# A change to a kernel

A Trainium2 kernel in raw Bass. Each change is traced through the code before it is run; then its result is given, and at the end why.

## The inputs

From the reference program:

~~~python
D_MODEL = 1024
BATCH = 1
SEQ = 256
DEPTH = 2
N_MIXERS = 2
EPS = 1e-6
GLA_HEADS = 4
GLA_DK = D_MODEL // 2 // GLA_HEADS
GLA_DV = D_MODEL // GLA_HEADS
GLA_GATE_RANK = 16
GLA_GATE_NORM = 16.0
GLA_CHUNK = 64
GLA_IN = 2 * GLA_HEADS * GLA_DK + 2 * GLA_HEADS * GLA_DV + GLA_GATE_RANK
MOBA_HEADS = 8
MOBA_HD = D_MODEL // MOBA_HEADS
MOBA_BLOCK = 256
MOBA_TOPK = 3
MOBA_QCHUNK = 64
MOBA_IN = 3 * MOBA_HEADS * MOBA_HD
ROPE_THETA = 10000.0
D_FF = 4 * D_MODEL
N_GLA_LAYERS = (DEPTH + 1) // 2
N_MOBA_LAYERS = DEPTH // 2
kernel_name = "hybrid_gla_moba_adaln_trunk"
_drawn_inputs = setup_inputs
def setup_inputs(seed: int = 0) -> dict:
    key = jax.random.key(seed)
    ks = jax.random.split(key, 20)
    D = D_MODEL
    nrm = lambda k, shape, fan_in: jax.random.normal(k, shape, jnp.float32) * (fan_in ** -0.5)
    x = jax.random.normal(ks[0], (BATCH, SEQ, D), jnp.float32)
    c = jax.random.normal(ks[1], (BATCH, D), jnp.float32)
    positions = jnp.broadcast_to(jnp.arange(SEQ, dtype=jnp.int32), (BATCH, SEQ))
    return {
        "x": x,
        "c": c,
        "positions": positions,
        "ada_w": nrm(ks[2], (DEPTH, D, 6 * D), D),
        "ada_b": 0.01 * jax.random.normal(ks[3], (DEPTH, 6 * D), jnp.float32),
        "norm_mix_g": 1.0 + 0.05 * jax.random.normal(ks[4], (DEPTH, D), jnp.float32),
        "norm_mlp_g": 1.0 + 0.05 * jax.random.normal(ks[5], (DEPTH, D), jnp.float32),
        "gla_w_in": nrm(ks[6], (N_GLA_LAYERS, D, GLA_IN), D),
        "gla_w_gate_up": nrm(ks[7], (N_GLA_LAYERS, GLA_GATE_RANK, GLA_HEADS * GLA_DK), GLA_GATE_RANK),
        "gla_b_gate": 0.01 * jax.random.normal(ks[8], (N_GLA_LAYERS, GLA_HEADS * GLA_DK), jnp.float32),
        "gla_onorm_g": 1.0 + 0.05 * jax.random.normal(ks[9], (N_GLA_LAYERS, GLA_DV), jnp.float32),
        "gla_w_out": nrm(ks[10], (N_GLA_LAYERS, GLA_HEADS * GLA_DV, D), GLA_HEADS * GLA_DV),
        "moba_w_in": nrm(ks[11], (N_MOBA_LAYERS, D, MOBA_IN), D),
        "moba_q_norm_g": 1.0 + 0.05 * jax.random.normal(ks[12], (N_MOBA_LAYERS, MOBA_HD), jnp.float32),
        "moba_k_norm_g": 1.0 + 0.05 * jax.random.normal(ks[13], (N_MOBA_LAYERS, MOBA_HD), jnp.float32),
        "moba_w_out": nrm(ks[14], (N_MOBA_LAYERS, MOBA_HEADS * MOBA_HD, D), MOBA_HEADS * MOBA_HD),
        "mlp_w1": nrm(ks[15], (DEPTH, D, D_FF), D),
        "mlp_w2": nrm(ks[16], (DEPTH, D_FF, D), D_FF),
    }
def setup_inputs(seed=0):
    import zlib
    import numpy as np
    out = dict(_drawn_inputs(seed))
    spreads = {}
    factors = {'gla_b_gate': 8.0, 'moba_q_norm_g': 8.0, 'moba_k_norm_g': 8.0}
    for name, (base, spread) in spreads.items():
        noise = np.random.default_rng([zlib.crc32(name.encode()), seed]).standard_normal(out[name].shape)
        drawn = base * np.exp(spread * noise) if base else spread * noise
        out[name] = __import__('jax').numpy.asarray(drawn.astype(out[name].dtype))
    for name, factor in factors.items():
        out[name] = (out[name] * factor).astype(out[name].dtype)
    return out
~~~

## The kernel

This version passes the check below. Parts that the changes do not touch are left out, as marked.

~~~python
from contextlib import ExitStack
import concourse.bass as bass
from concourse import mybir
F32 = mybir.dt.float32
F32R = mybir.dt.float32r
I32 = mybir.dt.int32
ALU = mybir.AluOpType
ACT = mybir.ActivationFunctionType
X_AXIS = mybir.AxisListType.X
P = 128
TB = 2
COLS = 512
# ... lines 13 to 19 left out
MAGIC = 1.5 * 2.0 ** 23
TWO_PI = (6.28125, 0.0019350051879882812, 3.019916050561733e-07)
def trunk_kernel(nc, x_d, c_d, pos_d, ada_w, ada_b, mix_g, mlp_g, gla_in, gla_up, gla_bg, gla_og,
                 gla_out, moba_in, moba_qg, moba_kg, moba_out, w1_d, w2_d, eye_d, keep_d, amask_d,
                 restart_d, invf_d, out_d):
    DEPTH, D = mix_g.shape
# ... lines 26 to 32 left out
    HD = moba_qg.shape[1]
    MH = D // HD
    NJ = w1_d.shape[2] // COLS
# ... lines 36 to 44 left out
    with ctx:
        def sb(name, shape, dt=F32):
            return ctx.enter_context(nc.sbuf_tensor(name, shape, dt))
        def sem(name):
            return ctx.enter_context(nc.semaphore(name))
# ... lines 50 to 53 left out
        ada_acc = sb("ada_acc", [P, ADA_ACC, COLS])
        x = sb("x", [P, TB, D])
# ... lines 56 to 59 left out
        gates = sb("gates", [P, 2, D])
# ... lines 61 to 63 left out
        rows = sb("rows", [P, P])
# ... lines 65 to 67 left out
        stat = sb("stat", [P, 192])
# ... lines 69 to 75 left out
        pos_i = sb("pos_i", [P, TB], I32)
        K1 = 1024
        ARENA = 14 * K1 + 512
        arena = sb("arena", [P, ARENA])
# ... lines 80 to 90 left out
        xn = area(0, TB, D)
        hT = area(2 * K1, KC, SEQ)
        relu = area(4 * K1, TB, COLS)
        sq = area(5 * K1, HC, SEQ)
        g_v = area(0, TB, D)
        silu_r = area(2 * K1, TB, D)
        g_tok = area(4 * K1, 2, TB, COLS)
        o_tok = area(4 * K1, TB, D)
# ... lines 99 to 110 left out
        b_tok = area(0, TB, COLS)
        b_t = area(1 * K1, TB, COLS)
        b_u = area(2 * K1, TB, COLS)
        b_r = area(3 * K1, TB, COLS)
        b_kT = area(4 * K1, MH, SEQ)
        b_qT = area(6 * K1, MH, SEQ)
        b_v = area(8 * K1, TB, D)
        b_sq = area(11 * K1 + 512, TB, COLS)
# ... lines 119 to 121 left out
        r_w = area(7 * K1, 8, TB * P)
        c_rows = area(2 * K1, P)[0:KC]
        ada_pre = [area((4 + 2 * i) * K1, KC // 2, COLS) for i in range(4)]
        ada_row = [area(13 * K1, 2, COLS)[0:97], area(10 * K1, 2, COLS)[0:97]]
        ps = ctx.enter_context(nc.psum_tensor("ps", [P, 8, COLS], F32))
# ... lines 127 to 132 left out
        tab_in, con_in, gb_in = sem("tab_in"), sem("con_in"), sem("gb_in")
# ... lines 134 to 151 left out
        in_out = sem("in_out")
# ... lines 153 to 155 left out
        dve_step, act_step = sem("dve_step"), sem("act_step")
        oT_ok = sem("oT_ok")
        z_p, kT_p, qT_p, kt_p, att_p, u_p, o_p, glr_p = (sem("z_p"), sem("kT_p"), sem("qT_p"), sem("kt_p"),
                                                         sem("att_p"), sem("u_p"), sem("o_p"), sem("glr_p"))
        glr_ok, z_ok, ez_ok, G_ok, eG_ok, kd_ok, qd_ok = (sem("glr_ok"), sem("z_ok"), sem("ez_ok"), sem("G_ok"),
                                                          sem("eG_ok"), sem("kd_ok"), sem("qd_ok"))
        kt_ok, zero_ok, att_ok, st_ok, oss_ok, or0_ok = (sem("kt_ok"), sem("zero_ok"), sem("att_ok"), sem("st_ok"),
                                                         sem("oss_ok"), sem("or0_ok"))
        on_ok, ot_ok = sem("on_ok"), sem("ot_ok")
        tok_used = sem("tok_used")
        bss_ok, br0_ok, rot_ok, rT_p, rT_ok = (sem("bss_ok"), sem("br0_ok"), sem("rot_ok"), sem("rT_p"),
                                               sem("rT_ok"))
        s_p, mx_ok, ex_ok, pn_ok, pT_p, pT_ok = (sem("s_p"), sem("mx_ok"), sem("ex_ok"), sem("pn_ok"),
                                                 sem("pT_p"), sem("pT_ok"))
        C_MIX, C_MLP = 0, DEPTH * KC
        C_BG = C_MLP + DEPTH * KC
# ... lines 172 to 179 left out
        A_NORM, A_OUT = [0, 8, 16, 28], [4, 24]
# ... lines 181 to 193 left out
        def ada_part(b, half):
            l, n = b // 12, b % 12
            src = ada_w[l, half * 4 * P:(half + 1) * 4 * P, n * COLS:(n + 1) * COLS]
            return src.rearrange("(k p) n -> p k n", p=P)
        @block.gpsimd
        def _(pool):
# ... lines 200 to 202 left out
            def load(l, n, half):
                src = ada_w[l, half * 4 * P:(half + 1) * 4 * P, bass.ds(n * COLS, COLS)]
                nc.gpsimd.dma_start(ada_raw[:, half], src.rearrange("(k p) n -> p k n", p=P)
# ... lines 206 to 219 left out
        def _(sp):
# ... lines 221 to 227 left out
            def load_piece(m, slot, src):
# ... lines 229 to 231 left out
                if src.shape[1] == COLS:
                    dst = dst.rearrange("p u (k n) -> p (u k) n", k=2)
                sp.dma_start(dst, src.rearrange("(k p) n -> p k n", p=P)).then_inc(raw_in[slot], 16)
# ... lines 235 to 240 left out
            def vec(at, n, src):
                sp.dma_start(rows[at:at + n, :], src).then_inc(vec_in, 16)
# ... lines 243 to 245 left out
            for l in range(DEPTH):
                for s in range(2):
                    vec(C_AB + (2 * l + s) * 2 * KC, 2 * KC,
                        ada_b[l, 3 * s * D:(3 * s + 2) * D].rearrange("(k p) -> k p", p=P))
            def constants():
# ... lines 251 to 257 left out
                sp.dma_start(onorm[:, :], gla_og.to_broadcast([P, DV])).then_inc(con_in, 16)
                sp.dma_start(restart.rearrange("p a b -> p (a b)"), restart_d.to_broadcast([P, GH * SEQ])
                             ).then_inc(con_in, 16)
                gate_biases(0)
            def gate_biases(l):
                for s in range(2):
                    sp.dma_start(gates[:, s], ada_b[l:l + 1, (3 * s + 2) * D:(3 * s + 3) * D].to_broadcast([P, D])
                                 ).then_inc(gb_in, 16)
            def rotary_in():
                sp.wait_ge(x_new, 2)
                with nc.allow_non_contiguous_dma(reason="256 numbers"):
                    sp.dma_start(pos_i[:, :], pos_d[0, :].rearrange("(b p) -> p b", p=P)).then_inc(tab_in, 16)
                sp.dma_start(r_w[:, 7, 0:HD // 2], invf_d.to_broadcast([P, HD // 2])).then_inc(tab_in, 16)
                sp.dma_start(r_w[:, 6, 0:HD], moba_qg.to_broadcast([P, HD])).then_inc(tab_in, 16)
                sp.dma_start(r_w[:, 6, HD:2 * HD], moba_kg.to_broadcast([P, HD])).then_inc(tab_in, 16)
# ... lines 273 to 319 left out
        def _(pe):
# ... lines 321 to 325 left out
            def project(u0, banks, a_wait=None, side={}):
                for u in range(4):
                    pe.wait_ge(lo_made, u0 + u + 1)
                    if a_wait is not None:
                        pe.wait_ge(a_ok, a_wait + u + 1)
                    for k in range(2):
                        for tb in range(TB):
                            z = three(ps[:, banks[tb], :], a_hi[:, 2 * u + k, tile(tb)],
                                      a_lo[:, 2 * u + k, tile(tb)], u, slice(k * COLS, (k + 1) * COLS),
                                      u == 0 and k == 0, u == 3 and k == 1)
                    z.then_inc(unit_used, 1)
                    if u in side:
                        side[u]()
            def project_tiles(u0, banks, a_wait=None, side={}, y_done=False):
                for tb in range(TB):
                    for u in range(4):
                        if tb == 0:
                            pe.wait_ge(lo_made, u0 + u + 1)
                        if a_wait is not None:
                            pe.wait_ge(a_ok, a_wait + 4 * tb + u + 1)
                        for k in range(2):
                            z = three(ps[:, banks[tb], :], a_hi[:, 2 * u + k, tile(tb)], a_lo[:, 2 * u + k, tile(tb)],
                                      u, slice(k * COLS, (k + 1) * COLS), u == 0 and k == 0, u == 3 and k == 1)
# ... lines 349 to 354 left out
            def fin_mods(v, bank):
                b0 = 12 * (v // 2) + 6 * (v % 2)
                pe.wait_ge(ada_mac, 8 * (ada_turn(b0 + 3) + 1))
                for i in range(4):
                    for q in range(4):
                        z = mm(ps[:, bank, 4 * i + q:4 * i + q + 1],
                               ada_acc[:, acc_slot(b0 + i), q * P:(q + 1) * P], ones[:, 0:1], start=True, stop=True)
                z.then_inc(mod_T, 1)
# ... lines 363 to 376 left out
            def ada_cols(i, bank, c0=0):
                pe.wait_ge(row_ok, i + 1)
                for q in range(4):
                    z = mm(ps[:, bank, c0 + q:c0 + q + 1], ada_row[i // 4][:, i % 2, q * P:(q + 1) * P],
                           ones[0:97, 0:1], start=True, stop=True)
                z.then_inc(col_T, 1)
# ... lines 383 to 394 left out
            def first_norm():
# ... lines 396 to 400 left out
                tr(ps[:, 5, 0:N_ROWS], rows[0:N_ROWS, :], eye[0:N_ROWS, 0:N_ROWS]).then_inc(vec_T, 1)
                ada_cols(0, 4)
# ... lines 403 to 407 left out
                ada_cols(1, 5)
            def out_project(l):
                v = 2 * l + 1
                def turn():
                    pe.wait_ge(a_ok, A_OUT[l] + 4)
# ... lines 413 to 419 stand in the diff
                base, m0 = mlp_base[l], l * NJ
                def turn(j, first=False):
                    pe.wait_ge(relu_ok, 2 * (m0 + j) + 2)
# ... lines 423 to 430 left out
                def down(u0, j, first):
                    for u in range(4):
                        pe.wait_ge(lo_made, u0 + u + 1)
                        if u % 2 == 0:
                            pe.wait_ge(m_ok, 2 * (m0 + j) + u // 2 + 1)
                        for tb in range(TB):
                            for h in range(2):
                                z = three(ps[:, y_bank(1, h, tb), :], m_hi[:, u, tile(tb)], m_lo[:, u, tile(tb)],
                                          u, slice(h * COLS, (h + 1) * COLS), first and u == 0, False)
# ... lines 440 to 444 left out
                project(base + 4, (0, 1), None, {1: lambda: turn(0, first=True)})
                down(base + 8, 0, True)
                with pe.Fori(1, NJ - 1) as j:
                    pe.wait_ge(relu_ok, 2 * j + 2 * m0 + 2)
                    project(8 * j + base + 4, (0, 1), None, {1: lambda: turn(j)})
                    down(8 * j + base + 8, j, False)
                j, u0 = NJ - 1, base + 4 * (2 * NJ - 1)
                turn(j)
                for i in range(2):
                    fin_gate(12 * l + 10 + i, i)
                for tb in range(TB):
                    for u in range(4):
                        if tb == 0:
                            pe.wait_ge(lo_made, u0 + u + 1)
                            if u % 2 == 0:
                                pe.wait_ge(m_ok, 2 * (m0 + j) + u // 2 + 1)
                        for h in range(2):
                            z = three(ps[:, y_bank(1, h, tb), :], m_hi[:, u, tile(tb)], m_lo[:, u, tile(tb)],
                                      u, slice(h * COLS, (h + 1) * COLS), False, u == 3)
# ... lines 464 to 467 left out
                        if l + 1 < DEPTH and (tb, u) == (0, 3):
                            fin_mods(v + 1, 2)
# ... lines 470 to 473 left out
            def gla():
# ... lines 475 to 546 left out
                def second_mods():
                    for i in range(2, 4):
                        for half in range(2):
                            ada_rows(ADA_FIRST[i], half, 4 + i)
                        ada_cols(i, 4 + i)
                sides = [{1: second_mods, 3: glr},
# ... lines 553 to 558 left out
                for n in range(6):
# ... lines 560 to 563 left out
                    project(mix_base[0] + 4 * n, (in_bank(n, 0), in_bank(n, 1)), 0 if n == 0 else None, sides[n])
# ... lines 565 to 569 left out
            def moba():
                def gate1():
# ... lines 572 to 574 left out
                def rows(i, half):
                    if i == 0:
                        pe.wait_ge(set_up, 3)
                    elif half == 0:
                        ada_cols(3 + i, 1, 4 * (i - 1))
                    ada_rows(18 + i, half, 0)
                def turn_rot(n):
                    pe.wait_ge(rot_ok, n + 1)
                    if n == 0:
                        pe.wait_ge(gate_ok, 6)
                    if n > 0:
                        pe.wait_ge(rT_ok, n)
                    for h in range(4):
                        for tb in range(TB):
                            z = tr(ps[:, 2 + h // 2, (h % 2) * SEQ + tb * P:(h % 2) * SEQ + (tb + 1) * P],
                                   b_r[:, tb, h * HD:(h + 1) * HD], eye[:, :])
                    z.then_inc(rT_p, 1)
# ... lines 592 to 607 left out
                def values(h):
                    pe.wait_ge(pT_ok, h + 1)
                    o = ps[:, 4 + h // 2, (h % 2) * SEQ:(h % 2 + 1) * SEQ]
                    mm(o, b_v[:, 0, h * HD:(h + 1) * HD], b_pT[:, h % 4, 0:SEQ], start=True, stop=True)
                    z = mm(o[:, P:2 * P], b_v[:, 1, h * HD:(h + 1) * HD], b_pT[:, h % 4, SEQ:3 * P],
# ... lines 613 to 623 stand in the diff
                    else:
                        pe.wait_ge(x_new, 3 + n)
                    u0, banks = mix_base[1] + 4 * n, (in_bank(n, 0), in_bank(n, 1))
                    if n == 0:
                        project_tiles(u0, banks, A_NORM[2], {(0, 3): lambda: turn_norm(2, 1)})
                    else:
                        project(u0, banks, None, sides[n])
# ... lines 631 to 653 left out
        def _(act):
            A = nc.scalar.activation
            steps = [0]
            def link(ins):
                steps[0] += 1
                ins.then_inc(act_step, 1)
                act.wait_ge(act_step, steps[0])
# ... lines 661 to 668 left out
            def squares(v, tb):
# ... lines 670 to 675 left out
                A(xn[:, tb], x[:, tb], ACT.Square, accum_out=stat[:, S_SS + i:S_SS + i + 1]).then_inc(ss_ok, 1)
                act.wait_ge(ss_ok, i + 1)
                A(stat[:, S_LN + i:S_LN + i + 1], stat[:, S_SS + i:S_SS + i + 1], ACT.Ln, scale=1.0 / D,
                  bias=eps[:, :]).then_inc(ln_ok, 1)
                act.wait_ge(ln_ok, i + 1)
                A(stat[:, S_R0 + i:S_R0 + i + 1], stat[:, S_LN + i:S_LN + i + 1], ACT.Exp, scale=-0.5
# ... lines 682 to 694 left out
            def ada_out(i):
                act.wait_ge(ada_pe, 2 * i + 2)
                if i >= 2:
                    act.wait_ge(col_T, i - 1)
                A(ada_row[i // 4][:, i % 2], ps[0:97, 6 + i % 2 if i < 4 else 0, :], ACT.Copy).then_inc(row_ok, 1)
            def first_norm():
                ada_out(0)
                for tb in range(TB):
                    squares(0, tb)
                ada_out(1)
# ... lines 705 to 707 left out
                for i in range(2, 4):
                    ada_out(i)
# ... lines 710 to 712 left out
            def norm(v):
                u0 = (mix_base, mlp_base)[v % 2][v // 2]
                hi_at(u0)
                squares(v, 0)
                hi_at(u0 + 1)
                hi_at(u0 + 2)
                modulate(v, tile(0), N_PAIRS[v])
                hi_at(u0 + 3)
# ... lines 721 to 726 left out
            def read_in(l, n, dst, func=ACT.Copy):
                act.wait_ge(unit_used, mix_base[l] + 4 * n + 4)
                for tb in range(TB):
                    A(dst[tb], ps[:, in_bank(n, tb), :], func).then_inc(in_out, 1)
            def gla():
# ... lines 732 to 734 left out
                def softplus():
                    act.wait_ge(z_ok, 1)
                    link(A(g_t, g_t, ACT.Exp))
# ... lines 738 to 748 left out
                def o_squares(pair):
                    act.wait_ge(o_p, pair + 1)
                    for tb in range(TB):
                        for h in (2 * pair, 2 * pair + 1):
                            j = S_O + 4 * tb + h
                            A(o_tok[:, tb, h * DV:(h + 1) * DV],
                              ps[:, 2 * pair + tb, (h % 2) * DV:(h % 2 + 1) * DV],
                              ACT.Square, accum_out=stat[:, j:j + 1]).then_inc(oss_ok, 1)
                def o_root():
                    act.wait_ge(oss_ok, 8)
                    link(A(stat[:, S_O + 8:S_O + 16], stat[:, S_O:S_O + 8], ACT.Ln, scale=1.0 / DV, bias=eps[:, :]))
                    A(stat[:, S_O + 16:S_O + 24], stat[:, S_O + 8:S_O + 16], ACT.Exp, scale=-0.5).then_inc(or0_ok, 1)
                def silu_set():
                    nc.scalar.preload_act_table_set(SETS_SILU_SIN)
                def ln_exp_set():
                    nc.scalar.preload_act_table_set(SETS_LN_EXP)
                def k_in():
                    read_in(0, 0, [g_tok[:, 0, tb] for tb in range(TB)])
                    glr()
                tasks = {
                    (1, 3): [k_in],
                    (2, 0): [softplus],
                    (2, 3): [lambda: read_in(0, 1, [g_tok[:, 1, tb] for tb in range(TB)]), decays],
                    (3, 2): [tail],
                    (3, 3): [lambda: read_in(0, 2, [g_v[:, tb, 0:COLS] for tb in range(TB)])],
                    (4, 3): [lambda: read_in(0, 3, [g_v[:, tb, COLS:D] for tb in range(TB)])],
                    (5, 2): [lambda: o_squares(0)],
# ... lines 776 to 783 stand in the diff
                        hi_at(mix_base[0] + 4 * n + u)
# ... lines 785 to 790 stand in the diff
                        act.wait_ge(tok_used, n)
                        act.wait_ge(rot_ok, n)
                    read_in(1, n, [b_tok[:, tb] for tb in range(TB)])
                    act.wait_ge(in_out, 12 + 2 * n + 2)
                    for tb in range(TB):
                        for h in range(4):
                            j = S_O + 4 * tb + h
                            z = A(b_sq[:, tb, h * HD:(h + 1) * HD], b_tok[:, tb, h * HD:(h + 1) * HD],
                                  ACT.Square, accum_out=stat[:, j:j + 1])
                    z.then_inc(bss_ok, 1)
                    act.wait_ge(bss_ok, n + 1)
                    link(A(stat[:, S_O + 8:S_O + 16], stat[:, S_O:S_O + 8], ACT.Ln, scale=1.0 / HD, bias=eps[:, :]))
                    A(stat[:, S_O + 16:S_O + 24], stat[:, S_O + 8:S_O + 16], ACT.Exp, scale=-0.5).then_inc(br0_ok, 1)
# ... lines 804 to 808 left out
                              ps[:, 2 + i, :].rearrange("p (h t) -> p h t", h=2), ACT.Copy)
                    z.then_inc(rT_ok, 1)
                def read_v(half):
# ... lines 812 to 822 stand in the diff
                        for t in tasks.get((n, u), []):
                            t()
                def exps(h):
                    act.wait_ge(mx_ok, 2 * h + 2)
                    for i, (a, b) in enumerate(((0, P), (P, 3 * P))):
                        j = S_MX + 6 * h + i
                        z = A(b_p[:, h % 4, a:b], b_p[:, h % 4, a:b], ACT.Exp, scale=-1.0, bias=stat[:, j:j + 1],
                              accum_out=stat[:, j + 2:j + 3])
# ... lines 831 to 845 left out
            def mlp(l):
# ... lines 847 to 858 left out
                def step(u0, round_, j, first=False, more=True, relu_more=True):
                    for c in range(4):
                        hi(u0 + c, c, round_)
                        if c == 1:
                            square(j, first)
                    if relu_more:
                        relus(j + 1, u0)
                    if more:
                        for c in range(4):
                            hi(u0 + 4 + c, 4 + c, round_)
# ... lines 869 to 875 left out
                j = NJ - 2
                step(base + 8 * NJ - 8, base // 8 + NJ - 1, j, more=False)
                for c in range(4):
# ... lines 879 to 886 stand in the diff
                n = TB * HD // 2
                A(r_w[:, 4:6, 0:n], r_w[:, 2:4, 0:n], ACT.Sin).then_inc(sc_ok, 1)
                nc.scalar.preload_act_table_set(SETS_LN_EXP)
            nc.scalar.preload_act_table_set(SETS_SILU_SIN)
            act.wait_ge(c_T, 1)
            A(c_act[:, :], ps[:, 4, 0:KC], ACT.Silu).then_inc(c_ok, 1)
# ... lines 893 to 905 left out
        def _(dve):
            V = nc.vector
            steps = [0]
            def link(ins):
                steps[0] += 1
                ins.then_inc(dve_step, 1)
                dve.wait_ge(dve_step, steps[0])
# ... lines 913 to 918 left out
            def ada(b, half, acc=None):
                acc = ada_acc[:, acc_slot(b)] if acc is None else acc
                t = ada_turn(b)
                dve.wait_ge(ada_sw_in[half], 16 * (b - 3))
                raw = ada_raw[:, half]
                for k in range(4):
                    w, s = raw[:, k], c_act[:, 4 * half + k:4 * half + k + 1]
                    if half == 0 and k == 0:
                        z = V.tensor_scalar(acc, w, s, None, ALU.mult)
                    else:
                        dve.wait_ge(ada_mac, 8 * t + 4 * half + k)
                        z = V.scalar_tensor_tensor(acc, w, s, acc, op0=ALU.mult, op1=ALU.add)
                    z.then_inc(ada_mac, 1)
            def first_mods(i, b, bank):
# ... lines 933 to 936 left out
                V.tensor_tensor(m, ps[:, bank, 0:4], cols[:, at:at + 4], ALU.add).then_inc(mod_red, 1)
                if vec == 1:
                    dve.wait_ge(mod_red, i + 1)
                    g = C_MIX + h.start
                    V.scalar_tensor_tensor(m, m, 1.0, cols[:, g:g + 4], op0=ALU.add, op1=ALU.mult
                                           ).then_inc(mod_ok, 1)
            def mods(v, bank):
                l, s = v // 2, v % 2
                if v == 3:
                    dve.wait_ge(col_T, 8)
                else:
                    dve.wait_ge(mod_T, v)
                at = C_AB + (4 * l + 2 * s) * KC
                V.tensor_tensor(modc[:, l, 2 * s:2 * s + 2].rearrange("p a k -> p (a k)"), ps[:, bank, 0:2 * KC],
                                cols[:, at:at + 2 * KC], ALU.add).then_inc(mod_red, 1)
                dve.wait_ge(mod_red, 4 + v)
                g = (C_MLP if s else C_MIX) + l * KC
                m = modc[:, l, 2 * s + 1]
                V.scalar_tensor_tensor(m, m, 1.0, cols[:, g:g + KC], op0=ALU.add, op1=ALU.mult
                                       ).then_inc(mod_ok, 1)
            def gate(i, bank):
                dve.wait_ge(gb_in, 32 * (i // 4 + 1))
                dve.wait_ge(gate_p, i + 1)
                g = gates[:, (i % 4) // 2, (i % 2) * COLS:(i % 2 + 1) * COLS]
                V.tensor_tensor(g, ps[:, bank, :], g, ALU.add).then_inc(gate_ok, 1)
            def newton(r, v, b, r0):
                link(V.tensor_tensor(b, v, r0, ALU.mult))
                link(V.tensor_tensor(b, b, r0, ALU.mult))
                link(V.tensor_scalar(b, b, -0.5, 1.5, ALU.mult, ALU.add))
                link(V.tensor_tensor(r, r0, b, ALU.mult))
            def scaled(v, tb):
                i = 2 * v + tb
                dve.wait_ge(ss_ok, i + 1)
                ss, r0, ms, b = [stat[:, a + i:a + i + 1] for a in (S_SS, S_R0, S_V, S_B)]
                link(V.tensor_scalar(ms, ss, 1.0 / D, EPS, ALU.mult, ALU.add))
                dve.wait_ge(r0_ok, i + 1)
                link(V.scalar_tensor_tensor(b, r0, ms, r0, op0=ALU.mult, op1=ALU.mult))
                link(V.tensor_scalar(b, b, -0.5, 1.5, ALU.mult, ALU.add))
                V.tensor_scalar(xn[:, tb], x[:, tb], r0, b, ALU.mult, ALU.mult).then_inc(xn_ok, 1)
            def modulate(v, ts, i0, a0, quarters=range(4), after=None):
                l, s = v // 2, v % 2
                dve.wait_ge(mod_ok, 2 + v if v else 1 + quarters[0] // 2)
                def odd(q):
# ... lines 980 to 982 left out
                    V.tensor_scalar(hT[:, k, ts], ps[:, bank, at + ts.start:at + ts.stop],
                                    modc[:, l, 2 * s + 1, k:k + 1], modc[:, l, 2 * s, k:k + 1],
                                    ALU.mult, ALU.add).then_inc(hD_ok, 1)
# ... lines 986 to 1006 left out
            def norm(v):
                l, s = v // 2, v % 2
                u0 = (mix_base, mlp_base)[s][l]
                lo_at(u0)
                scaled(v, 0)
                lo_at(u0 + 1)
                lo_at(u0 + 2)
                modulate(v, tile(0), N_PAIRS[v], A_NORM[v])
                dve.wait_ge(unit_used, u0)
                for half in ((1,) if s else (0, 1)):
                    residual(1 - s, 1 - s, half, 1, half == 1)
                lo_at(u0 + 3)
                scaled(v, 1)
                modulate(v, tile(1), N_PAIRS[v] + 4, A_NORM[v] + 4)
            def a_low(i, q, src, ts):
                dve.wait_ge(ahi_ok, i + 1)
                V.tensor_tensor(a_lo[:, 2 * q:2 * q + 2, ts], src, a_hi[:, 2 * q:2 * q + 2, ts].bitcast(F32),
                                ALU.subtract).then_inc(a_ok, 1)
            def o_low(l, qs=range(4)):
                for q in qs:
                    a_low(A_OUT[l] + q, q, ps[:, 4 + q, :].rearrange("p (c t) -> p c t", c=2), slice(0, SEQ))
            def residual(mlp_, s, half, tb, last):
                cs = slice(half * COLS, (half + 1) * COLS)
                t = xn[:, tb, cs]
                link(V.tensor_tensor(t, ps[:, y_bank(mlp_, half, tb), :], gates[:, s, cs], ALU.mult))
                z = V.tensor_tensor(x[:, tb, cs], x[:, tb, cs], t, ALU.add)
                if last:
                    z.then_inc(x_new, 1)
# ... lines 1035 to 1042 stand in the diff
                    residual(0, 0, 0, tb, False)
                dve.wait_ge(y_ok, 2 * l + 1)
                residual(0, 0, 1, 0, True)
            def gla():
                def logits():
                    dve.wait_ge(z_p, 1)
                    for h in range(GH):
                        z = V.tensor_scalar(g_z[:, h], ps[:, h // 2, (h % 2) * SEQ:(h % 2 + 1) * SEQ],
                                            cols[:, C_BG + h:C_BG + h + 1], None, ALU.add)
                    link(z)
                    V.scalar_tensor_tensor(g_t, g_z, -1.0, g_z, op0=ALU.mult, op1=ALU.min).then_inc(z_ok, 1)
                def cumulate():
                    dve.wait_ge(ez_ok, 1)
                    dve.wait_ge(con_in, 64)
                    link(V.scalar_tensor_tensor(g_z, g_z, 0.0, g_t, op0=ALU.min, op1=ALU.subtract))
                    flat = "p h t -> p (h t)"
                    link(V.tensor_tensor_scan(g_s.rearrange(flat), restart.rearrange("p a b -> p (a b)"),
                                              g_z.rearrange(flat), 0.0, ALU.mult, ALU.add))
                    G = g_s.rearrange("p h (c i) -> p (h c) i", i=L)
                    V.tensor_tensor(g_t.rearrange("p h (c i) -> p (h c) i", i=L),
                                    G[:, :, L - 1:L].to_broadcast([P, GH * NCH, L]), G, ALU.subtract).then_inc(G_ok, 1)
                def keys():
                    dve.wait_ge(kT_p, 1)
                    dve.wait_ge(eG_ok, 2)
                    for i in range(2):
                        kT = ps[:, 2 + i, :].rearrange("p (h t) -> p h t", h=2)
                        V.tensor_tensor(k_inv[:, 2 * i:2 * i + 2], kT, g_i[:, 2 * i:2 * i + 2], ALU.mult)
                        z = V.tensor_tensor(k_tailT[:, 2 * i:2 * i + 2], kT, g_t[:, 2 * i:2 * i + 2], ALU.mult)
                    z.then_inc(kd_ok, 1)
                def queries():
# ... lines 1073 to 1075 left out
                    for i in range(2):
                        qT = ps[:, i, :].rearrange("p (h t) -> p h t", h=2)
                        z = V.scalar_tensor_tensor(q_dec[:, 2 * i:2 * i + 2], qT, float(DK) ** -0.5,
                                                   g_e[:, 2 * i:2 * i + 2], op0=ALU.mult, op1=ALU.mult)
# ... lines 1080 to 1083 left out
                def masked():
                    dve.wait_ge(zero_ok, 1)
                    dve.wait_ge(att_p, 1)
                    for tb in range(TB):
                        z = V.copy_predicated(att[:, tb], keep[:, None, :].to_broadcast([P, GH, P]),
                                              ps[:, tb, :].rearrange("p (h q) -> p h q", h=GH))
                    z.then_inc(att_ok, 1)
                def states(h):
                    dve.wait_ge(u_p, h + 1)
                    b = 2 * (h % 2)
                    link(V.tensor_copy(state[1][:, h], ps[:, b, 0:DV]))
                    link(V.scalar_tensor_tensor(state[2][:, h], state[1][:, h], dec[:, h, 1:2], ps[:, b + 1, 0:DV],
                                                op0=ALU.mult, op1=ALU.add))
                    V.scalar_tensor_tensor(state[3][:, h], state[2][:, h], dec[:, h, 2:3], ps[:, b, DV:2 * DV],
                                           op0=ALU.mult, op1=ALU.add).then_inc(st_ok, 1)
                def o_scales():
                    dve.wait_ge(or0_ok, 1)
                    ss, r0, v, b, r = [stat[:, S_O + a:S_O + a + 8] for a in (0, 16, 24, 32, 40)]
                    link(V.tensor_scalar(v, ss, 1.0 / DV, EPS, ALU.mult, ALU.add))
                    newton(r, v, b, r0)
                def normed(pair):
                    r = stat[:, S_O + 40:S_O + 48]
                    for tb in range(TB):
                        for h in (2 * pair, 2 * pair + 1):
                            z = V.scalar_tensor_tensor(o_tok[:, tb, h * DV:(h + 1) * DV],
                                                       ps[:, 2 * pair + tb, (h % 2) * DV:(h % 2 + 1) * DV],
                                                       r[:, 4 * tb + h:4 * tb + h + 1], onorm[:, :],
                                                       op0=ALU.mult, op1=ALU.mult)
                    z.then_inc(on_ok, 1)
                def gated(pair):
                    cs = slice(pair * COLS, (pair + 1) * COLS)
                    dve.wait_ge(in_out, 10 + 2 * pair)
                    dve.wait_ge(on_ok, pair + 1)
                    for tb in range(TB):
                        z = V.tensor_tensor(o_tok[:, tb, cs], o_tok[:, tb, cs], silu_r[:, tb, cs], ALU.mult)
                    z.then_inc(ot_ok, 1)
                tasks = {
# ... lines 1121 to 1132 stand in the diff
                        for t in tasks.get((n, u), []):
                            t()
                        if (n, u) in adas:
                            ada(*adas[n, u])
                o_low(0, range(2))
                for i in range(2):
                    gate(i, 2 + i)
                o_low(0, range(2, 4))
                ada(9, 1)
            def moba():
                def cosines(n):
                    dve.wait_ge(in_out, 12 + 2 * n + 2)
                    t = tab[:, 1 - n % 2, 0].rearrange("p (a d) -> p a d", a=TB)
                    for tb in range(TB):
                        V.tensor_tensor(b_t[:, tb].rearrange("p (h d) -> p h d", h=4),
                                        b_tok[:, tb].rearrange("p (h d) -> p h d", h=4),
                                        t[:, tb:tb + 1].to_broadcast([P, 4, HD]), ALU.mult).then_inc(dve_step, 1)
                        steps[0] += 1
                def rotate(n):
                    t = tab[:, 1 - n % 2, 1].rearrange("p (a s d) -> p a s d", a=TB, s=2)
                    for tb in range(TB):
                        src = b_tok[:, tb].rearrange("p (h s d) -> p h s d", h=4, s=2)
                        dst = b_u[:, tb].rearrange("p (h s d) -> p h s d", h=4, s=2)
                        for s in range(2):
                            z = V.tensor_tensor(dst[:, :, s], src[:, :, 1 - s],
                                                t[:, tb, s:s + 1].to_broadcast([P, 4, HD // 2]), ALU.mult)
                    z.then_inc(tok_used, 1)
                    dve.wait_ge(tok_used, n + 1)
                    link(V.tensor_tensor(b_t, b_t, b_u, ALU.add))
                def scale(n):
                    dve.wait_ge(br0_ok, n + 1)
                    ss, r0, v, b, r = [stat[:, S_O + a:S_O + a + 8] for a in (0, 16, 24, 32, 40)]
                    link(V.tensor_scalar(v, ss, 1.0 / HD, EPS, ALU.mult, ALU.add))
                    newton(r, v, b, r0)
                    if n > 0:
                        dve.wait_ge(rT_p, n)
                    V.tensor_tensor(b_r.rearrange("p a (h d) -> p (a h) d", h=4),
                                    b_t.rearrange("p a (h d) -> p (a h) d", h=4),
                                    r[:, :, None].to_broadcast([P, 8, HD]), ALU.mult).then_inc(rot_ok, 1)
# ... lines 1172 to 1187 stand in the diff
                        dve.wait_ge(pT_p, h - 3)
                    for i, (a, b) in enumerate(((0, P), (P, 3 * P))):
                        j = S_MX + 6 * h + i
                        V.tensor_tensor_reduce(b_p[:, h % 4, a:b], ps[:, h % 2, a:b], amask[:, a:b],
                                               -float(HD) ** -0.5, -NEG, ALU.add, ALU.min, stat[:, j:j + 1]
                                               ).then_inc(mx_ok, 1)
                def normal(h):
                    dve.wait_ge(ex_ok, h + 1)
                    j = S_MX + 6 * h
                    link(V.reciprocal(stat[:, j + 4:j + 6], stat[:, j + 2:j + 4]))
                    for i, (a, b) in enumerate(((0, P), (P, 3 * P))):
                        z = V.tensor_scalar(b_p[:, h % 4, a:b], b_p[:, h % 4, a:b], stat[:, j + 4 + i:j + 5 + i], None,
                                            ALU.mult)
# ... lines 1201 to 1207 left out
            def mlp(l):
# ... lines 1209 to 1219 left out
                def step(u0, j, first=False, more=True, ada_b=None, ada_slot=None):
                    for c in range(4):
                        lo(u0 + c, c)
                        if c == 1:
                            hidden(j, u0 - 4, first)
                        if not more and ada_b is not None and c in (1, 3):
                            ada(ada_b, c // 2)
                    if more:
                        for c in range(4):
                            lo(u0 + 4 + c, 4 + c)
                            if ada_b is not None and c in (1, 3):
                                ada(ada_b, c // 2, ada_slot)
                for u in range(4):
                    lo_at(base + 4 + u)
                    if u in (1, 3):
                        ada(12 * l + 10, u // 2)
                b = 12 * l + 11
                step(base + 8, 0, first=True, ada_b=b, ada_slot=ada_acc[:, acc_slot(b)])
                with dve.Fori(1, NJ - 2) as j:
                    more = dict(ada_b=j + 11, ada_slot=ada_acc[:, bass.ds(j - 1, 1), :].rearrange("p a n -> p (a n)")
                                ) if l == 0 else {}
# ... lines 1241 to 1253 stand in the diff
                dve.wait_ge(y_ok, 2 * l + 2)
                for half in range(2):
                    residual(1, 1, half, 0, half == 1)
                if l + 1 < DEPTH:
                    mods(2 * l + 2, 2)
                else:
# ... lines 1260 to 1290 stand in the diff
                H2 = HD // 2
                for which in range(2):
                    gain = r_w[:, 6, which * HD:(which + 1) * HD]
                    for tb in range(TB):
                        sin, cos = r_w[:, 4, tb * H2:(tb + 1) * H2], r_w[:, 5, tb * H2:(tb + 1) * H2]
                        o = tab[:, which].rearrange("p a (b s d) -> p a b s d", b=TB, s=2)
                        for s in range(2):
                            V.tensor_tensor(o[:, 0, tb, s], cos, gain[:, s * H2:(s + 1) * H2], ALU.mult)
                            V.scalar_tensor_tensor(o[:, 1, tb, s], sin, 1.0 if s else -1.0,
                                                   gain[:, (1 - s) * H2:(2 - s) * H2], op0=ALU.mult, op1=ALU.mult)
            V.memset(eps[:, :], EPS)
            V.memset(ones[:, :], 1.0).then_inc(set_up, 1)
            V.memset(ps[:, 6:8, :], 0.0).then_inc(set_up, 1)
            first_norm()
            for l in range(DEPTH):
                if l == 0:
# ... lines 1307 to 1318 left out
def kernel(**inputs):
# ... lines 1320 to 1324 left out
    after = i[:, None] <= i[None, :]
# ... lines 1326 to 1336 left out
    for name in _INS + list(consts):
        a = _np.ascontiguousarray(inputs[name] if name in inputs else consts[name])
        arrays[f"in_{name}_dram"] = a
        args.append(nc.dram_tensor(f"in_{name}_dram", a.shape, _mybir.dt.from_np(a.dtype), kind="ExternalInput").ap())
    for n, (shape, dtype) in enumerate(_OUTS):
        dt = _mybir.dt.from_np(_np.dtype(dtype))
        args.append(nc.dram_tensor(f"out_{n}_dram", shape, dt, kind="ExternalOutput").ap())
# ... lines 1344 to 1347 left out
~~~

## The check

Each version is built for the chip and then run in the instruction-level simulator with its race detector on. The run must end, and the outputs must be finite and agree with the reference within bounds. A version can fail by a data race, a semaphore race, a deadlock, NaN or inf, wrong values, a read of memory that it has not written, or a refusal by the build. The simulator fills memory that was never written with NaN and refuses most reads of bytes that still belong to an earlier tile.

## Change 1, to the kernel above

~~~diff
--- before.py
+++ after.py
@@ -413,7 +413,7 @@
                     pe.wait_ge(mod_red, 4 + v)
                     turn_norm(v, 0)
                 u0 = mix_base[l] + 6 * 4
-                project(u0, (0, 1), A_OUT[l], {1: lambda: fin_mods(v, 4)} if l == 0 else {})
+                project(u0, (0, 1), A_OUT[l], {3: lambda: fin_mods(v, 4)} if l == 0 else {})
                 pe.wait_ge(gate_ok, 4 * l + 2)
                 project_tiles(u0 + 4, (2, 3), None, {(1, 2): turn}, y_done=True)
             def mlp(l):
@@ -613,11 +613,11 @@
                            start=False, stop=True, skip_group_check=True)
                     if h % 2 == 1:
                         z.then_inc(oT_ok, 1)
-                sides = [{}, {1: gate1}] + [{3: (lambda n=n: turn_rot(n))} for n in range(4)]
+                sides = [{}, {0: gate1}] + [{3: (lambda n=n: turn_rot(n))} for n in range(4)]
                 for i in range(4):
                     for half in range(2):
-                        sides[1 + i][2 * half] = lambda i=i, half=half: rows(i, half)
-                sides[5][0] = lambda: ada_cols(7, 1, 12)
+                        sides[1 + i][1 + half] = lambda i=i, half=half: rows(i, half)
+                sides[5][1] = lambda: ada_cols(7, 1, 12)
                 for n in range(6):
                     if n >= 2:
                         pe.wait_ge(in_out, 12 + 2 * (n - 1))
@@ -776,8 +776,7 @@
                     (5, 3): [lambda: o_squares(1), o_root],
                     (6, 0): [silu_set,
                              lambda: read_in(0, 4, [silu_r[:, tb, 0:COLS] for tb in range(TB)], ACT.Silu)],
-                    (6, 3): [lambda: read_in(0, 5, [silu_r[:, tb, COLS:D] for tb in range(TB)], ACT.Silu),
-                             ln_exp_set],
+                    (6, 2): [lambda: read_in(0, 5, [silu_r[:, tb, COLS:D] for tb in range(TB)], ACT.Silu)],
                 }
                 for n in range(1, 7):
                     for u in range(4):
@@ -785,6 +784,7 @@
                         for t in tasks.get((n, u), []):
                             t()
                 o_hi(0)
+                ln_exp_set()
             def moba():
                 def stats(n):
                     if n > 0:
@@ -812,11 +812,12 @@
                     read_in(1, 4 + half, [b_v[:, tb, half * COLS:(half + 1) * COLS] for tb in range(TB)])
                 tasks = {}
                 for n in range(4):
-                    tasks.setdefault((n + 2, 2), []).append(lambda n=n: ada_out(4 + n))
+                    tasks.setdefault((n + 2, 3), []).append(lambda n=n: ada_out(4 + n))
                     tasks.setdefault((n + 1, 3), []).append(lambda n=n: stats(n))
                     tasks.setdefault((n + 3 if n < 3 else 6, 3 if n == 3 else 0), []).append(lambda n=n: read_rot(n))
                 tasks[(5, 3)] = [lambda: read_v(0)]
                 tasks[(6, 3)] = [lambda: read_v(1), lambda: read_rot(3)]
+                tasks[1, 0] = [sines]
                 for n in range(1, 7):
                     for u in range(4):
                         hi_at(mix_base[1] + 4 * n + u)
@@ -879,8 +880,6 @@
                     hi(base + 8 * NJ - 4 + c, 4 + c, base // 8 + NJ - 1)
                     if c == 1:
                         square(NJ - 1)
-                        if l == 0:
-                            sines()
             def sines():
                 nc.scalar.preload_act_table_set(SETS_SILU_SIN)
                 act.wait_ge(sc_arg, 1)
@@ -1035,8 +1034,8 @@
             def out_project(l):
                 for u in range(4):
                     lo_at(mix_base[l] + 28 + u)
-                    if u == 1 and l == 0:
-                        mods(1, 4)
+                if l == 0:
+                    mods(1, 4)
                 dve.wait_ge(unit_used, mix_base[l] + 28)
                 dve.wait_ge(gate_ok, 4 * l + 2)
                 for tb in range(TB):
@@ -1121,12 +1120,13 @@
                     (2, 0): [logits], (2, 1): [cumulate], (2, 3): [keys], (3, 1): [queries, zero],
                     (3, 3): [masked], (4, 2): [lambda: states(0)], (4, 3): [lambda: states(1)],
                     (5, 0): [lambda: states(2)], (5, 1): [lambda: states(3)],
-                    (6, 0): [o_scales, lambda: normed(0), lambda: normed(1)],
+                    (5, 3): [lambda: ada(9, 0), o_scales, lambda: normed(0)],
+                    (6, 0): [lambda: normed(1)],
                     (6, 1): [lambda: gated(0)],
                     (6, 3): [lambda: gated(1)],
                 }
                 adas = {(n, 2 * half): (3 + n, half) for n in range(1, 6) for half in range(2)}
-                adas[6, 1] = (9, 0)
+                adas[2, 3] = adas.pop((2, 2))
                 for n in range(1, 7):
                     for u in range(4):
                         lo_at(mix_base[0] + 4 * n + u)
@@ -1172,16 +1172,16 @@
                 def gate1():
                     for i in range(2):
                         gate(4 + i, 2 + i)
-                tasks = {(1, 3): [gate1]}
+                tasks = {(1, 3): [tables, gate1]}
                 for n in range(4):
                     tasks[n + 2, 0] = [lambda n=n: cosines(n), lambda n=n: rotate(n)]
                     tasks[n + 2, 2] = [lambda n=n: scale(n)]
+                tasks[6, 2] = [lambda: mods(3, 1)]
                 for n in range(1, 7):
                     for u in range(4):
                         lo_at(mix_base[1] + 4 * n + u)
                         for t in tasks.get((n, u), []):
                             t()
-                mods(3, 1)
                 def top(h):
                     dve.wait_ge(s_p, h + 1)
                     if h >= 4:
@@ -1241,13 +1241,13 @@
                     step(8 * j + base + 8, j, **more)
                 step(base + 8 * NJ - 8, NJ - 2, more=False, ada_b=12 + NJ - 3 if l == 0 else None)
                 if l == 0:
-                    angles()
+                    angles(0)
                 for c in range(4):
                     lo(base + 8 * NJ - 4 + c, 4 + c)
                     if c == 1:
                         hidden(NJ - 1, base + 8 * NJ - 4)
                 if l == 0:
-                    tables()
+                    angles(1)
                 for i in range(2):
                     gate(4 * l + 2 + i, i)
                 dve.wait_ge(gate_ok, 4 * l + 4)
@@ -1260,31 +1260,33 @@
                     dve.wait_ge(unit_used, base + 8 * NJ)
                     for half in range(2):
                         residual(1, 1, half, 1, half == 1)
-            def angles():
-                dve.wait_ge(tab_in, 64)
-                pos = stat[:, 188:190]
-                link(V.tensor_copy(pos, pos_i[:, :]))
+            def angles(again):
                 H2 = HD // 2
                 W = TB * H2
                 ang, n, r = r_w[:, 0, 0:W], r_w[:, 4:6, 0:W], r_w[:, 2:4, 0:W]
-                for tb in range(TB):
-                    z = V.tensor_scalar(ang[:, tb * H2:(tb + 1) * H2], r_w[:, 7, 0:H2], pos[:, tb:tb + 1], None,
-                                        ALU.mult)
-                link(z)
-                for i, turn in enumerate((0.0, 0.25)):
-                    z = V.tensor_scalar(n[:, i], ang, 1.0 / (2.0 * 3.141592653589793), turn, ALU.mult, ALU.add)
-                link(z)
-                src = r_w[:, 0:1, 0:W].to_broadcast([P, 2, W])
-                for again in range(2):
-                    if again:
-                        link(V.tensor_scalar(n, r, 1.0 / (2.0 * 3.141592653589793), None, ALU.mult))
-                    link(V.tensor_scalar(n, n, MAGIC, None, ALU.add))
-                    link(V.tensor_scalar(n, n, -MAGIC, None, ALU.add))
-                    for part in TWO_PI:
-                        link(V.scalar_tensor_tensor(r, n, -part, src, op0=ALU.mult, op1=ALU.add))
-                        src = r
-                    if not again:
-                        link(V.tensor_scalar(r[:, 1], r[:, 1], 1.5707963267948966, None, ALU.add))
+                if not again:
+                    dve.wait_ge(tab_in, 64)
+                    pos = stat[:, 188:190]
+                    link(V.tensor_copy(pos, pos_i[:, :]))
+                    for tb in range(TB):
+                        z = V.tensor_scalar(ang[:, tb * H2:(tb + 1) * H2], r_w[:, 7, 0:H2], pos[:, tb:tb + 1], None,
+                                            ALU.mult)
+                    link(z)
+                    for i, turn in enumerate((0.0, 0.25)):
+                        z = V.tensor_scalar(n[:, i], ang, 1.0 / (2.0 * 3.141592653589793), turn, ALU.mult, ALU.add)
+                    link(z)
+                    src = r_w[:, 0:1, 0:W].to_broadcast([P, 2, W])
+                else:
+                    link(V.tensor_scalar(n, r, 1.0 / (2.0 * 3.141592653589793), None, ALU.mult))
+                    src = r
+                link(V.tensor_scalar(n, n, MAGIC, None, ALU.add))
+                link(V.tensor_scalar(n, n, -MAGIC, None, ALU.add))
+                for part in TWO_PI:
+                    link(V.scalar_tensor_tensor(r, n, -part, src, op0=ALU.mult, op1=ALU.add))
+                    src = r
+                if not again:
+                    link(V.tensor_scalar(r[:, 1], r[:, 1], 1.5707963267948966, None, ALU.add))
+                    return
                 V.tensor_scalar(r, r, 3.1415925, -3.1415925, ALU.min, ALU.max).then_inc(sc_arg, 1)
             def tables():
                 dve.wait_ge(sc_ok, 1)
~~~

### Trace

1. The diff, in order.
 - PE `out_project`: `fin_mods(v, 4)` moves from side 1 to side 3 (bank 4, `ada_mac`, `mod_T`).
 - PE `moba` sides: `gate1` moves to (1,0), `rows(i, half)` to `sides[1+i][1+half]`, `ada_cols(7, 1, 12)` to `sides[5][1]` (`ada_pe`, `row_ok`, `col_T`, banks 0 and 1).
 - ACT `gla`: the last `read_in` moves to (6,2), and `ln_exp_set` goes after `o_hi(0)`.
 - ACT `moba`: `ada_out(4+n)` moves from `(n+2, 2)` to `(n+2, 3)`, and `sines` is added at (1,0).
 - ACT `mlp`: the `sines` call is removed.
 - DVE `out_project`: `mods(1, 4)` comes after the four `lo_at`.
 - DVE `gla`: `ada(9, 0)`, `o_scales` and `normed(0)` move to (5,3); `ada(5, 1)` moves to (2,3).
 - DVE `moba`: `tables` at (1,3), `mods(3, 1)` at (6,2).
 - DVE `mlp`: `angles` is split in two and `tables` removed (`r_w`, `tab`, `sc_arg`, `sc_ok`).

2. Is bank 4 free for `fin_mods(1, 4)`? `o_low` reads `ps[:, 4 + q, :]` and increments `a_ok`. Side 3 follows `pe.wait_ge(a_ok, a_wait + u + 1)` with u = 3, so all four reads are done. `fin_mods` needs block b0+3 = 6+3 = 9, which `ada(9, 1)` finishes at the end of DVE `gla`, needing nothing from this side. DVE then makes units 28 to 31. PE increments `unit_used` for each of units 24 to 27 before the side runs, so slot reuse does not block DVE. `mods(1, 4)` waits `mod_T` 1. PE's `turn` waits `mod_red` 5, and DVE issues that before any residual wait. No cycle.

3. GLA moves. ACT at (5,3) already runs `o_squares(1), o_root`; DVE at (5,3) now waits `or0_ok`. DVE's next unit, 24, needs ACT's `hi_at` at (6,0), which ACT issues after `o_root`. So `o_p` 2 never depended on DVE work past (5,3), apart from lines left out. `normed(0)` writes columns 0 to 511 of `o_tok` after `or0_ok`, which follows all eight squares. The `ada` order is (8,0), (8,1), (9,0), (9,1), so the self-wait `8 * t + 4 * half + k` still holds. The pop of (2,2) to (2,3) leaves (5,0), (5,1), (6,0) in order. `read_in(0, 5, ...)` at (6,2) waits for units through 23, whose lo parts exist by (5,3). `gated(1)` waits `in_out` 12 = 6 × 2. Closed.

4. The split of `angles`. The first call ends with a linked `r[:, 1]` update. The second computes `n` from `r`, sets `src = r`, and repeats the linked reduction. The arithmetic matches the old loop. `sc_arg` is incremented once.

5. Do `r_w` contents survive until `sines` and `tables`? `r_w` spans 7K to 9K of the arena. Slots 2:4 are 7.5K to 8K, and 4:6 are 8K to 8.5K. `norm(2)` uses `xn` at 0 to 2K and `hT` at 2K to 4K. `b_qT` (6K to 8K) is written by `read_rot` from (4,0) onward, after `rot_ok`, which DVE issues after `tables`. `b_v` (8K to 10K) is written from (5,3). Those writes come later than the reads. ACT at (1,0) waits `sc_arg` 1 from the previous MLP, and DVE at (1,3) waits `sc_ok`; ACT reaches (1,0) without needing `tables`. No cycle there.

6. Is `tab` ordered between `tables` and `cosines(0)`? The writes in `tables` carry no increment. Formerly `dve.wait_ge(gate_ok, 4 * l + 4)` followed them. Now `gate(4)`, `gate(5)` and one `lo_at` follow, then `dve.wait_ge(in_out, 14)`. That value comes from ACT reading projection 0, whose lo units predate `tables`. No printed wait puts the table writes before that read. The Trainium skill's VectorE page says the drain does not make a same-engine read-after-write safe, but also that one intervening DVE op removed the measured staleness. Three or more ops lie between here, and the body of `lo_at` is left out. This is a possible data race, not a certain one.

7. Now the ACT task dictionary in `moba`, built by hand. The loop appends `ada_out(4+n)` at `(n+2, 3)`:
 - n = 0: (2,3) gets `ada_out(4)`; (1,3) gets `stats(0)`.
 - n = 1: (3,3) gets `ada_out(5)`; (2,3) gets `stats(1)`.
 - n = 2: (4,3) gets `ada_out(6)`; (3,3) gets `stats(2)`.
 - n = 3: (5,3) gets `ada_out(7)`; (4,3) gets `stats(3)`; (6,3) gets `read_rot(3)`.
 Next comes `tasks[(5, 3)] = [lambda: read_v(0)]`, an assignment and not an append. The list at (5,3) held `ada_out(7)`, which is discarded. In the old code that entry sat at (5,2) and survived. The (6,3) assignment names `read_rot(3)` again, so nothing is lost there. `tasks[1, 0] = [sines]` hits an empty key.

8. Who waits for the lost increment? `ada_out(i)` ends in `.then_inc(row_ok, 1)`. Calls 0 to 3 in `first_norm` give 4, and calls 4, 5, 6 give 7. PE runs `sides[5][1] = lambda: ada_cols(7, 1, 12)`, whose first line is `pe.wait_ge(row_ok, i + 1)`, that is 8. Is this side itself overwritten? `sides[5]` begins as `{3: turn_rot(3)}`, and `rows` fills `sides[1]` to `sides[4]`, so key 1 stays. No other printed line increments `row_ok`. The wait at 8 is never met.

9. Consequence: PE stops in projection 5 after unit 1, so unit 22 of this projection group is never used. ACT's `read_v(1)` needs `unit_used` through projection 5 and never proceeds. DVE's `mods(3, 1)` at (6,2) waits `col_T` 8, while the missing `ada_cols` leaves it at 7. Nothing downstream supplies `row_ok`, so the stop holds on every schedule.

10. Remaining PE sides: `rows(i, half)` for i ≥ 1, half 0, calls `ada_cols(3+i, 1, ...)` at `sides[1+i][1]`, needing `row_ok` 4+i. For i = 1 that is 5, from `ada_out(4)` at ACT (2,3). ACT can reach (2,3) while PE is in projection 2, since hi unit 11 needs only slots freed by projection 1. For i = 3 it is 7, from `ada_out(6)` at (4,3), likewise reachable. Only i = 7 fails. In `sides[1]`, `gate1` at 0 and `rows` at 1 and 2 do not collide.

11. Weighing. The overwritten `tasks[(5, 3)]` loses an increment that PE waits for, a certain hang. The unordered `tab` read at (2,0) would come earlier in time, but hinges on `lo_at` and on how the detector treats a distant same-engine read. The certain fault ranks first: the forecast is a deadlock with PE waiting for `row_ok` 8.

Verdict before the run: it deadlocks (chance of passing: 3 in 100).

### Result

The version failed with a data race.

~~~text
RaceCondition: Single-core race (core 0)
READ(arena) without proper synchronization with prior op WRITE(arena) which is DVE instruction #425, but this READ is only synchronized with DVE instructions through #413.
Prior Instruction I-4233 : DVE TensorTensor out=[dt.float32@arena_set+14336:[[14848, 128], [1, 64]]] in=[dt.float32@arena_set+8448:[[14848, 128], [1, 64]], dt.float32@arena_set+8832:[[14848, 128], [1, 64]]] op=AluOpType.mult 
Current Instruction I-4250 : DVE TensorTensor wait:S[in_out]>=14 out=[dt.float32@arena_set+1024:[[14848, 128], [1, 512]]] in=[dt.float32@arena_set:[[14848, 128], [1, 512]], dt.float32@arena_set+14336:[[14848, 128], [0, 4], [1, 128]]] op=AluOpType.mult  update:S[dve_step]++1
~~~

## Trying a fix

Step 6 found it: I-4233 (#425) is a `tables` write of `tab` at 14336; I-4250 is `cosines(0)`, which is synchronized with DVE only through #413. A wait for `gate_ok` 6 must follow the gates. Steps 7 and 8's lost `ada_out(7)` needs an append.

~~~diff
--- before.py
+++ after.py
@@ -816,5 +816,5 @@
                     tasks.setdefault((n + 1, 3), []).append(lambda n=n: stats(n))
                     tasks.setdefault((n + 3 if n < 3 else 6, 3 if n == 3 else 0), []).append(lambda n=n: read_rot(n))
-                tasks[(5, 3)] = [lambda: read_v(0)]
+                tasks[(5, 3)].append(lambda: read_v(0))
                 tasks[(6, 3)] = [lambda: read_v(1), lambda: read_rot(3)]
                 tasks[1, 0] = [sines]
@@ -1142,4 +1142,5 @@
             def moba():
                 def cosines(n):
+                    dve.wait_ge(gate_ok, 6)
                     dve.wait_ge(in_out, 12 + 2 * n + 2)
                     t = tab[:, 1 - n % 2, 0].rearrange("p (a d) -> p a d", a=TB)
~~~

`gate(5)` brings `gate_ok` to 6 and follows every `tables` write on the same engine, so the wait covers #425; DVE issued that gate itself, so nothing new can block. With `ada_out(7)` kept, `row_ok` reaches 8 and `col_T` 8, before `read_v(0)` waits for projection 4. Its input, `rows(3, 1)`, comes at `sides[4][2]`. The remaining risk is a later fault behind the race, in left-out attention or bank code. Chance of passing: 85 in 100.

The patched version passed the check.

The run confirms the two edits together on this check, not on a chip. Neither was run alone, so the hang in steps 7 to 9 rests on the code. The note before the run placed `col_T` 8 too early: only `ada_out(7)`, which brings `row_ok` to 8, stands before `read_v(0)`, while `col_T` 8 comes from `ada_cols(7, 1, 12)` at `sides[5][1]`, which PE reaches after projection 4.

The patch cures the race: `gate_ok` 6 comes from DVE work behind the table writes. It also holds `cosines(0)` until both gates complete, which the tables alone did not need. The moved calls stay; for later `n` the wait is already met.

## Why change 1 failed

The rule, from the message and from the code's own `link` pattern, is that a DVE read of what DVE wrote needs a DVE wait on an increment that covers the write, or an explicit drain. Before the change, `dve.wait_ge(gate_ok, 4 * l + 4)` after `tables` counted later DVE work and so covered those writes.

On a chip, the VectorE page of the Trainium skill says that DRAIN does not protect such a read, but that one intervening DVE op removed the measured staleness. Both `gate` instructions intervene, so stale data is unlikely there. Not run.

The trace in hindsight. Step 6 found the exact pair and its missing wait, then called it "a possible data race, not a certain one", and step 11 ranked the hang "first". It let the chip's measured behaviour after an intervening op weigh against the checker's rule. The code wraps dependent DVE operations in `link`, and the old `gate_ok` wait followed `tables`; both were signs that queue order is not enough for the check. The race is met at (2,0), before PE reaches `sides[5][1]`, so it came first in time, as step 11 itself noted.

Steps 7 and 8 hold by the code: the assignment to `tasks[(5, 3)]` drops `ada_out(7)`. That hang was not seen, since the race came first, and the patched version appends to the list instead.

To carry over. When a block of writes moves past a same-engine wait that used to cover it, find the new wait that covers the writes before their first read. If none does, rank that race by where it is met, ahead of a later certain hang.
